# A change to a kernel

A Trainium2 kernel in Tile. Each change is traced through the code before it is run; then its result is given, and at the end why.

## The inputs

From the reference program:

~~~python
D_MODEL = 2048
BATCH = 1
SEQ = 256
DEPTH = 1
DEC_BATCH = 8
DEC_SEQ = 4
PAST_LEN = 2048
PAGE_SIZE = 128
D_MIX = D_MODEL
D_CONV = D_MIX // 2
N_CONV_HEADS = 4
D_POOL = D_MIX - D_CONV
N_POOL_GROUPS = 4
POOL_GROUP_W = D_POOL // N_POOL_GROUPS
POOL_WINDOWS = (2, 4, 8, 16)
POOL_MAX = 16
CONV_W = 31
D_FF = 4 * D_MODEL
D_IN = 2 * D_CONV + D_POOL
EPS = 1e-6
kernel_name = "hymba_style_conformer_conv_multiscale_pool_decoder_step"
_drawn_inputs = setup_inputs
def setup_inputs(seed: int = 0) -> dict:
    key = jax.random.key(seed)
    ks = jax.random.split(key, 20)
    n = jax.random.normal
    f32 = jnp.float32
    return {
        "x_prompt": n(ks[0], (BATCH, SEQ, D_MODEL), f32),
        "x_sample": n(ks[1], (DEC_BATCH, DEC_SEQ, D_MODEL), f32),
        "state_conv": 0.5 * n(ks[2], (DEPTH, DEC_BATCH, CONV_W - 1, D_CONV), f32),
        "state_pool": n(ks[3], (DEPTH, DEC_BATCH, POOL_MAX - 1, D_POOL), f32),
        "norm1_g": 1.0 + 0.02 * n(ks[4], (DEPTH, D_MODEL), f32),
        "w_in": n(ks[5], (DEPTH, D_MODEL, D_IN), f32) * D_MODEL ** -0.5,
        "b_in": 0.02 * n(ks[6], (DEPTH, D_IN), f32),
        "conv_w": n(ks[7], (DEPTH, CONV_W, D_CONV), f32) * CONV_W ** -0.5,
        "conv_b": 0.02 * n(ks[8], (DEPTH, D_CONV), f32),
        "ln_g": 1.0 + 0.02 * n(ks[9], (DEPTH, D_CONV), f32),
        "ln_b": 0.02 * n(ks[10], (DEPTH, D_CONV), f32),
        "pool_w": n(ks[11], (DEPTH, N_POOL_GROUPS, POOL_GROUP_W, POOL_GROUP_W), f32) * POOL_GROUP_W ** -0.5,
        "pool_scale": 1.0 + 0.1 * n(ks[12], (DEPTH, D_POOL), f32),
        "w_out": n(ks[13], (DEPTH, D_MIX, D_MODEL), f32) * D_MIX ** -0.5,
        "norm2_g": 1.0 + 0.02 * n(ks[14], (DEPTH, D_MODEL), f32),
        "w_ff1": n(ks[15], (DEPTH, D_MODEL, D_FF), f32) * D_MODEL ** -0.5,
        "w_ff2": n(ks[16], (DEPTH, D_FF, D_MODEL), f32) * D_FF ** -0.5,
        "norm_f": 1.0 + 0.02 * n(ks[17], (D_MODEL,), f32),
    }
def setup_inputs(seed=0):
    import zlib
    import numpy as np
    out = dict(_drawn_inputs(seed))
    spreads = {}
    factors = {'conv_b': 3.792, 'ln_g': 6.448, 'ln_b': 7.948, 'norm2_g': 3.435, 'norm_f': 2.812}
    for name, (base, spread) in spreads.items():
        noise = np.random.default_rng([zlib.crc32(name.encode()), seed]).standard_normal(out[name].shape)
        drawn = base * np.exp(spread * noise) if base else spread * noise
        out[name] = __import__('jax').numpy.asarray(drawn.astype(out[name].dtype))
    for name, factor in factors.items():
        out[name] = (out[name] * factor).astype(out[name].dtype)
    return out
~~~

## The kernel

This version passes the check below.

~~~python
from contextlib import ExitStack, contextmanager
import concourse.bass as bass
import concourse.tile as tile
from concourse import mybir
from concourse._compat import with_exitstack
from concourse.masks import make_identity
F32 = mybir.dt.float32
F32R = mybir.dt.float32r
AF = mybir.ActivationFunctionType
ALU = mybir.AluOpType
AX = mybir.AxisListType
PSUM = bass.MemoryType.PSUM
P = 128
D = 2048
SEQ = 256
NB, NS = 8, 4
T = SEQ + NB * NS
TB = T // 3
DC = DP = 1024
DFF = 8192
CW = 31
CH = CW - 1
PH = 15
EPS = 1e-6
KT = D // P
N8 = DC // P
WINDOWS = (2, 4, 8, 16)
FCH = 2048
US = CH + NS
UO = CH + SEQ
UL = UO + NB * US
ZS = PH + NS
ZO = PH + SEQ
ZL = ZO + NB * ZS
LATER = 1000000
VEC = (("norm1_g", 16), ("b_in", 24), ("conv_b", 8), ("ln_g", 8), ("ln_b", 8), ("pool_scale", 8), ("norm2_g", 16), ("norm_f", 16))
OFF, NV = {}, 0
for _k, _n in VEC:
    OFF[_k] = NV
    NV += _n
CWO = NV
NV += N8 * CW
@with_exitstack
def trunk_kernel(ctx: ExitStack, tc: tile.TileContext, io):
    nc = tc.nc
    const = ctx.enter_context(tc.tile_pool(name="const", bufs=1))
    rowp = ctx.enter_context(tc.tile_pool(name="rowp", bufs=4))
    wraw = ctx.enter_context(tc.tile_pool(name="wraw", bufs=3))
    wspl = ctx.enter_context(tc.tile_pool(name="wspl", bufs=4))
    actp = ctx.enter_context(tc.tile_pool(name="actp", bufs=64))
    tmpp = ctx.enter_context(tc.tile_pool(name="tmpp", bufs=8))
    prdp = ctx.enter_context(tc.tile_pool(name="prdp", bufs=2))
    acc = ctx.enter_context(tc.tile_pool(name="acc", bufs=4, space=PSUM))
    cvp = ctx.enter_context(tc.tile_pool(name="cvp", bufs=2, space=PSUM))
    msp = ctx.enter_context(tc.tile_pool(name="msp", bufs=2, space=PSUM))
    seen = {}
    def nm(s):
        seen[s] = seen.get(s, 0) + 1
        return f"{s}{seen[s]}"
    @contextmanager
    def later(by=LATER):
        tc.cur_priority += by
        yield
        tc.cur_priority -= by
    def row(name):
        return rowp.tile([P, T], F32, name=nm(name), tag="row")
    def act(name, dt=F32R):
        return actp.tile([P, T], dt, name=nm(name), tag="act")
    def tmp(name, n=T):
        return tmpp.tile([P, n], F32, name=nm(name), tag="tmp", padded_shape=[P, ZL])
    def ms(name, n=512):
        return msp.tile([P, n], F32, name=nm(name), tag="ms", padded_shape=[P, 512])
    def f32(t):
        return t[:].bitcast(F32)
    def samples(ap, n):
        return ap.rearrange("p (b t) -> p b t", t=n)
    vec = const.tile([P, NV], F32, name="vec")
    xT = const.tile([P, KT, T], F32, name="xT")
    u_all = const.tile([P, N8, UL], F32, name="u_all")
    z_all = const.tile([P, N8, ZL], F32, name="z_all")
    def v(key, j):
        return vec[:, OFF[key] + j : OFF[key] + j + 1]
    def load(src):
        raw = wraw.tile([P, 8, 256], F32, name=nm("wr"), tag="wr")
        nc.sync.dma_start(raw, src)
        return raw
    w_in = io["w_in"][0].rearrange("(k p) n -> p k n", p=P)
    def pair_src(i, k0, n):
        return w_in[:, k0 : k0 + n, 0 : 2 * DC].rearrange("p k (s c q) -> p k s c q", s=2, q=P)[:, :, :, i, :]
    def load_pair(i, kb, pieces=1, between=()):
        raw = wraw.tile([P, 8, 2, P], F32, name=nm("wr"), tag="wr")
        n = 8 // pieces
        for a in range(pieces):
            for s in range(2):
                nc.sync.dma_start(raw[:, a * n : (a + 1) * n, s, :], pair_src(i, 8 * kb + a * n, n)[:, :, s, :])
            if a < len(between):
                between[a]()
        return raw[:].rearrange("p k s q -> p k (s q)")
    nc.sync.dma_start(vec, io["vec"])
    def load_x(q):
        nc.sync.dma_start(xT[:, 4 * q : 4 * q + 4, :], io["xT"][:, 4 * q : 4 * q + 4, :])
    load_x(0)
    raw0 = load_pair(0, 0, 2, (lambda: load_x(1), lambda: load_x(2)))
    raw1 = load_pair(0, 1, 2, (lambda: load_x(3),))
    ident = const.tile([TB, TB], F32, name="ident")
    make_identity(nc, ident)
    ones = const.tile([P, P], F32, name="ones")
    nc.vector.memset(ones, 1.0)
    rcnt = const.tile([P, PH], F32, name="rcnt")
    for t in range(PH):
        nc.gpsimd.memset(rcnt[:, t : t + 1], 1.0 / (t + 1))
    nc.gpsimd.memset(u_all[:, :, 0:CH], 0.0)
    nc.gpsimd.memset(z_all[:, :, 0:PH], 0.0)
    def rsqrt_rows(total, scale):
        pt = ms("pt", 3)
        for j in range(3):
            nc.tensor.matmul(pt[:TB, j : j + 1], total[:, j * TB : (j + 1) * TB], ones[:, 0:1], start=True, stop=True)
        s = [const.tile([TB, 3], F32, name=nm("st")) for _ in range(4)]
        nc.vector.tensor_scalar(s[0], pt[:TB, 0:3], scale, EPS, op0=ALU.mult, op1=ALU.add)
        nc.scalar.activation(s[1], s[0], AF.Sqrt)
        nc.vector.reciprocal(s[2], s[1])
        nc.vector.tensor_tensor(s[3], s[2], s[2], op=ALU.mult)
        nc.vector.scalar_tensor_tensor(out=s[3], in0=s[3], scalar=-0.5, in1=s[0], op0=ALU.mult, op1=ALU.mult)
        nc.vector.scalar_tensor_tensor(out=s[2], in0=s[3], scalar=1.5, in1=s[2], op0=ALU.add, op1=ALU.mult)
        dg = tmp("dg")
        for j in range(3):
            nc.vector.tensor_scalar(dg[:TB, j * TB : (j + 1) * TB], ident, s[2][:, j : j + 1], None, op0=ALU.mult)
        pr = ms("pr")
        nc.tensor.matmul(pr[:, :T], ones[:TB, :], dg[:TB, :], start=True, stop=True)
        return pr
    turn = {"n": 0}
    def split(raw, share=0):
        parts = []
        for h in range(2):
            hi = wspl.tile([P, 4, 256], F32R, name=nm("whi"), tag="whi")
            lo = wspl.tile([P, 4, 256], F32R, name=nm("wlo"), tag="wlo")
            src = raw[:, 4 * h : 4 * h + 4, :]
            nc.scalar.copy(hi, src)
            turn["n"] += share
            if turn["n"] >= 8:
                turn["n"] -= 8
                eng = nc.gpsimd
            else:
                eng = nc.vector
            eng.tensor_tensor(lo, src, f32(hi), op=ALU.subtract)
            parts.append((hi, lo))
        def get(k, m):
            hi, lo = parts[k // 4]
            return hi[:, k % 4, m * P : (m + 1) * P], lo[:, k % 4, m * P : (m + 1) * P]
        return get
    def gemm(banks, gets, rhs, m_outer=False):
        n = len(rhs)
        order = [(k, m) for k in range(n) for m in range(len(banks))]
        if m_outer:
            order.sort(key=lambda km: km[1])
        for k, m in order:
            (xh, xl), b = rhs[k], banks[m][:, :T]
            wh, wl = gets[k // 8](k % 8, m)
            nc.tensor.matmul(b, wh, xh, start=k == 0, stop=False)
            nc.tensor.matmul(b, wh, xl, start=False, stop=False)
            nc.tensor.matmul(b, wl, xh, start=False, stop=k == n - 1)
    def bank2():
        return [acc.tile([P, 512], F32, name=nm("ac"), tag="ac") for _ in range(2)]
    hx = []
    for k in range(KT):
        hh, hl = act("hh"), act("hl")
        nc.scalar.activation(hh, xT[:, k, :], AF.Copy, scale=v("norm1_g", k))
        nc.vector.scalar_tensor_tensor(out=hl, in0=xT[:, k, :], scalar=v("norm1_g", k), in1=f32(hh), op0=ALU.mult, op1=ALU.subtract)
        hx.append((hh, hl))
    SH = 3
    gets0 = [split(raw0, SH), split(raw1, SH)]
    ssx = row("ssx")
    sq4 = prdp.tile([P, 2, T], F32, name=nm("sq4"), tag="prd", padded_shape=[P, 2, 496])
    for q in range(8):
        if q == 0:
            nc.gpsimd.tensor_tensor(sq4, xT[:, 0:2, :], xT[:, 0:2, :], op=ALU.mult)
        else:
            sq = prdp.tile([P, 2, T], F32, name=nm("sqx"), tag="prd", padded_shape=[P, 2, 496])
            nc.scalar.activation(sq, xT[:, 2 * q : 2 * q + 2, :], AF.Square)
            nc.gpsimd.tensor_tensor(sq4, sq4, sq, op=ALU.add)
    nc.gpsimd.tensor_tensor(ssx, sq4[:, 0, :], sq4[:, 1, :], op=ALU.add)
    rb = row("rb")
    cs = []
    sum_c = row("sum_c")
    for i in range(N8):
        gets = gets0 if i == 0 else [split(load_pair(i, kb), SH) for kb in range(2)]
        if i == 0:
            nc.sync.dma_start(u_all[:, :, UO:UL], io["hist_c"])
        if i == 4:
            nc.sync.dma_start(z_all[:, :, ZO:ZL], io["hist_p"])
        bk = bank2()
        gemm(bk, gets, hx)
        if i == 0:
            nc.scalar.copy(rb, rsqrt_rows(ssx, 1.0 / D)[:, :T])
        up = u_all[:, i, 0:UO]
        us = samples(u_all[:, i, UO:UL], US)
        ta, tg = tmp("ta"), tmp("tg")
        nc.vector.tensor_tensor(tg, bk[1][:, :T], rb, op=ALU.mult)
        nc.vector.tensor_tensor(ta, bk[0][:, :T], rb, op=ALU.mult)
        nc.scalar.activation(tg, tg, AF.Sigmoid, bias=v("b_in", 8 + i))
        for out, a, b in ((up[:, CH:UO], ta[:, :SEQ], tg[:, :SEQ]), (us[:, :, CH:US], samples(ta[:, SEQ:T], NS), samples(tg[:, SEQ:T], NS))):
            nc.vector.scalar_tensor_tensor(out=out, in0=a, scalar=v("b_in", i), in1=b, op0=ALU.add, op1=ALU.mult)
        c = act("c", F32)
        with later():
            pc = cvp.tile([P, SEQ], F32, name=nm("pc"), tag="cv", padded_shape=[P, 512])
            cwv = vec[:, CWO + i * CW : CWO + (i + 1) * CW]
            nc.vector.tensor_scalar(pc, up[:, 0:SEQ], cwv[:, 0:1], v("conv_b", i), op0=ALU.mult, op1=ALU.add)
            for w in range(1, CW):
                dst = pc if w < CW - 1 else c[:, 0:SEQ]
                nc.vector.scalar_tensor_tensor(out=dst, in0=up[:, w : w + SEQ], scalar=cwv[:, w : w + 1], in1=pc, op0=ALU.mult, op1=ALU.add)
            prd = prdp.tile([P, NB, NS, CW], F32, name=nm("prd"), tag="prd", padded_shape=[P, NB, NS, CW])
            for t in range(NS):
                nc.gpsimd.tensor_tensor(prd[:, :, t, :], us[:, :, t : t + CW], cwv[:, None, :].to_broadcast([P, NB, CW]), op=ALU.mult)
            cso = c[:, SEQ:T]
            nc.vector.tensor_reduce(samples(cso, NS), prd, axis=AX.X, op=ALU.add)
            nc.scalar.activation(cso, cso, AF.Identity, bias=v("conv_b", i))
            if i == 0:
                nc.gpsimd.tensor_copy(sum_c, c)
            else:
                nc.gpsimd.tensor_tensor(sum_c, sum_c, c, op=ALU.add)
        cs.append(c)
    with later(2 * LATER):
        nc.gpsimd.dma_start(io["u_out"], u_all[:, :, UO - CH : UL])
    order = (3, 2, 1, 0)
    dd = {}
    for g in order:
        gets = []
        for kb in range(2):
            c0 = 2 * DC + g * 256
            gets.append(split(load(w_in[:, 8 * kb : 8 * kb + 8, c0 : c0 + 256]), SH))
        bk = bank2()
        gemm(bk, gets, hx)
        for m in range(2):
            i = 2 * g + m
            z = z_all[:, i, :]
            zs = samples(z[:, ZO:ZL], ZS)
            tz = tmp("tz")
            nc.vector.tensor_tensor(tz, bk[m][:, :T], rb, op=ALU.mult)
            nc.scalar.activation(z[:, PH:ZO], tz[:, 0:SEQ], AF.Identity, bias=v("b_in", 16 + i))
            nc.scalar.activation(zs[:, :, PH:ZS], samples(tz[:, SEQ:T], NS), AF.Identity, bias=v("b_in", 16 + i))
            s, w = z, 1
            while w < WINDOWS[g]:
                s2 = tmp("s", ZL)
                nc.gpsimd.tensor_tensor(s2[:, 2 * w - 1 :], s[:, 2 * w - 1 :], s[:, w - 1 : ZL - w], op=ALU.add)
                s, w = s2, 2 * w
            d = tmp("d")
            ss = samples(s[:, ZO:ZL], ZS)
            nc.vector.scalar_tensor_tensor(out=d[:, 0:SEQ], in0=s[:, PH:ZO], scalar=1.0 / w, in1=z[:, PH:ZO], op0=ALU.mult, op1=ALU.subtract)
            nc.vector.scalar_tensor_tensor(
                out=samples(d[:, SEQ:T], NS), in0=ss[:, :, PH:], scalar=1.0 / w, in1=zs[:, :, PH:], op0=ALU.mult, op1=ALU.subtract
            )
            e = tmp("e", PH)
            nc.gpsimd.tensor_tensor(e[:, 0 : w - 1], s[:, PH : PH + w - 1], rcnt[:, 0 : w - 1], op=ALU.mult)
            nc.gpsimd.tensor_tensor(d[:, 0 : w - 1], e[:, 0 : w - 1], z[:, PH : PH + w - 1], op=ALU.subtract)
            dh, dl = act("dh"), act("dl")
            nc.scalar.copy(dh, d)
            nc.vector.tensor_tensor(dl, d, f32(dh), op=ALU.subtract)
            dd[i] = (dh, dl)
    with later(2 * LATER):
        nc.gpsimd.dma_start(io["z_out"], z_all[:, :, ZO - PH : ZL])
    getp = split(load(io["pool_w"][0].rearrange("g (k p) e -> p (g k) e", p=P)), SH)
    mixp = {}
    for g in order:
        bk = bank2()
        gemm(bk, [lambda k, m, g=g: getp(2 * g + k, m)], [dd[2 * g], dd[2 * g + 1]])
        for m in range(2):
            i = 2 * g + m
            mh, ml = act("ph"), act("pl")
            nc.scalar.activation(mh, bk[m][:, :T], AF.Copy, scale=v("pool_scale", i))
            nc.vector.scalar_tensor_tensor(out=ml, in0=bk[m][:, :T], scalar=v("pool_scale", i), in1=f32(mh), op0=ALU.mult, op1=ALU.subtract)
            mixp[i] = (mh, ml)
    w_out = io["w_out"][0].rearrange("(k p) n -> p k n", p=P)
    korder = [2 * g + m for g in order for m in range(2)]
    for g in range(8):
        get = split(load(w_out[:, 8:16, g * 256 : (g + 1) * 256]), SH)
        bk = bank2()
        gemm(bk, [lambda k, m, get=get: get(korder[k], m)], [mixp[k] for k in korder])
        for m in range(2):
            nc.vector.tensor_tensor(xT[:, 2 * g + m, :], xT[:, 2 * g + m, :], bk[m][:, :T], op=ALU.add)
    pmean = ms("pmean")
    nc.tensor.matmul(pmean[:, :T], ones, sum_c, start=True, stop=True)
    mean = row("mean")
    nc.scalar.mul(mean, pmean[:, :T], 1.0 / DC)
    ssc = row("ssc")
    for i in range(N8):
        nc.vector.tensor_tensor(cs[i], cs[i], mean, op=ALU.subtract)
        if i == 0:
            nc.scalar.activation(ssc, cs[i], AF.Square)
        else:
            q = tmp("q")
            nc.scalar.activation(q, cs[i], AF.Square)
            nc.vector.tensor_tensor(ssc, ssc, q, op=ALU.add)
    rl = rsqrt_rows(ssc, 1.0 / DC)
    mixc = []
    for i in range(N8):
        n = tmp("n")
        nc.vector.tensor_tensor(n, cs[i], rl[:, :T], op=ALU.mult)
        mh, ml = act("mh"), act("ml")
        cc = tmp("cc")
        nc.scalar.activation(cc, n, AF.Silu, bias=v("ln_b", i), scale=v("ln_g", i))
        nc.scalar.copy(mh, cc)
        nc.gpsimd.tensor_tensor(ml, cc, f32(mh), op=ALU.subtract)
        mixc.append((mh, ml))
    x1 = []
    ss2 = row("ss2")
    for g in range(8):
        get = split(load(w_out[:, 0:8, g * 256 : (g + 1) * 256]))
        bk = bank2()
        gemm(bk, [get], mixc)
        for m in range(2):
            k = 2 * g + m
            xk = xT[:, k, :]
            nc.vector.tensor_tensor(xk, xk, bk[m][:, :T], op=ALU.add)
            ah, al = act("ah"), act("al")
            nc.scalar.activation(ah, xk, AF.Copy, scale=v("norm2_g", k))
            nc.vector.scalar_tensor_tensor(out=al, in0=xk, scalar=v("norm2_g", k), in1=f32(ah), op0=ALU.mult, op1=ALU.subtract)
            x1.append((ah, al))
            if k == 0:
                nc.scalar.activation(ss2, xk, AF.Square)
            else:
                q = tmp("q")
                nc.scalar.activation(q, xk, AF.Square)
                nc.gpsimd.tensor_tensor(ss2, ss2, q, op=ALU.add)
    r2 = row("r2")
    w1 = io["w_ff1"][0].rearrange("(k p) n -> p k n", p=P)
    w2 = io["w_ff2"][0].rearrange("(k p) n -> p k n", p=P)
    ssf = row("ssf")
    for ch in range(DFF // FCH):
        fx = []
        for g in range(FCH // 256):
            c0 = ch * FCH + g * 256
            gets = [split(load(w1[:, 8 * kb : 8 * kb + 8, c0 : c0 + 256])) for kb in range(2)]
            bk = bank2()
            gemm(bk, gets, x1)
            if ch == 0 and g == 0:
                nc.scalar.copy(r2, rsqrt_rows(ss2, 1.0 / D)[:, :T])
            for m in range(2):
                t = tmp("t")
                nc.vector.scalar_tensor_tensor(out=t, in0=bk[m][:, :T], scalar=0.0, in1=r2, op0=ALU.max, op1=ALU.mult)
                f = tmp("f")
                nc.scalar.activation(f, t, AF.Square)
                fh, fl = act("fh"), act("fl")
                nc.scalar.copy(fh, f)
                nc.vector.tensor_tensor(fl, f, f32(fh), op=ALU.subtract)
                fx.append((fh, fl))
        last = ch == DFF // FCH - 1
        for g in range(8):
            k0 = ch * KT
            gets = [split(load(w2[:, k0 + 8 * kb : k0 + 8 * kb + 8, g * 256 : (g + 1) * 256])) for kb in range(2)]
            bk = bank2()
            gemm(bk, gets, fx, m_outer=last and g == 7)
            for m in range(2):
                k = 2 * g + m
                xk = xT[:, k, :]
                nc.vector.tensor_tensor(xk, xk, bk[m][:, :T], op=ALU.add)
                if last:
                    if k == 0:
                        nc.scalar.activation(ssf, xk, AF.Square)
                    else:
                        q = tmp("q")
                        nc.scalar.activation(q, xk, AF.Square)
                        nc.vector.tensor_tensor(ssf, ssf, q, op=ALU.add)
                    nc.scalar.activation(xk, xk, AF.Copy, scale=v("norm_f", k))
    rf = rsqrt_rows(ssf, 1.0 / D)
    for k0, n in ((0, 2), (2, 4), (6, 4), (10, 4), (14, 2)):
        xk = xT[:, k0 : k0 + n, :]
        nc.vector.tensor_tensor(xk, xk, rf[:, None, :T].to_broadcast([P, n, T]), op=ALU.mult)
        nc.sync.dma_start(io["yT"][:, k0 : k0 + n, :], xk)
def kernel(**inputs):
    import numpy as np
    import concourse.bacc as _bacc
    import concourse.tile as _tile
    from concourse import mybir as _mybir
    from concourse.bass_utils import run_bass_kernel_spmd as _run
    a = {k: np.asarray(x) for k, x in inputs.items()}
    def cols(x):
        return x.reshape(-1, P).T
    def history(x, room):
        h = x.shape[1]
        x = np.pad(x, ((0, 0), (0, NS), (0, 0))).reshape(NB, room, N8, P)
        return x.transpose(3, 2, 0, 1).reshape(P, N8, NB * room)
    conv_w = a["conv_w"][0].reshape(CW, N8, P).transpose(2, 1, 0).reshape(P, N8 * CW)
    x = np.concatenate([a["x_prompt"].reshape(SEQ, D), a["x_sample"].reshape(NB * NS, D)])
    arrays = {
        "vec": np.concatenate([cols(a[k].reshape(-1)) for k, _ in VEC] + [conv_w], axis=1),
        "xT": x.T.reshape(KT, P, T).transpose(1, 0, 2),
        "hist_c": history(a["state_conv"][0], US),
        "hist_p": history(a["state_pool"][0], ZS),
        **{k: a[k] for k in ("w_in", "pool_w", "w_out", "w_ff1", "w_ff2")},
    }
    arrays = {f"in_{k}": np.ascontiguousarray(x) for k, x in arrays.items()}
    outs = {"yT": (P, KT, T), "u_out": (P, N8, UL - UO + CH), "z_out": (P, N8, ZL - ZO + PH)}
    nc = _bacc.Bacc("TRN2", target_bir_lowering=False, num_devices=1)
    io = {k[3:]: nc.dram_tensor(k, x.shape, _mybir.dt.from_np(x.dtype), kind="ExternalInput").ap() for k, x in arrays.items()}
    for k, shape in outs.items():
        io[k] = nc.dram_tensor(f"out_{k}", shape, F32, kind="ExternalOutput").ap()
    with _tile.TileContext(nc) as tc:
        trunk_kernel(tc, io)
    r = _run(nc, [arrays], core_ids=[0]).results[0]
    y = r["out_yT"].transpose(1, 0, 2).reshape(D, T).T
    def state(x, h):
        x = x.transpose(2, 1, 0).reshape(-1, N8 * P)
        return x[None, None, :h], x[h:].reshape(1, NB, h + NS, N8 * P)[:, :, NS:]
    cp, cs = state(r["out_u_out"], CH)
    pp, ps = state(r["out_z_out"], PH)
    return tuple(np.ascontiguousarray(o) for o in (y[:SEQ].reshape(1, SEQ, D), y[SEQ:].reshape(NB, NS, D), cp, pp, cs, ps))
~~~

## The check

Each version is built for the chip and then run in the instruction-level simulator with its race detector on. The run must end, and the outputs must be finite and agree with the reference within bounds. A version can fail by a data race, a semaphore race, a deadlock, NaN or inf, wrong values, a read of memory that it has not written, or a refusal by the build. The simulator fills memory that was never written with NaN and refuses most reads of bytes that still belong to an earlier tile. Tile gives a tile its slot at its first write; tiles of one tag take their slots in the order in which the code first writes them, while other ready work may be reordered; a deadlock over slots is found when the kernel is built.

## Change 1, to the kernel above

~~~diff
--- before.py
+++ after.py
@@ -47,7 +47,7 @@
     rowp = ctx.enter_context(tc.tile_pool(name="rowp", bufs=4))
     wraw = ctx.enter_context(tc.tile_pool(name="wraw", bufs=3))
     wspl = ctx.enter_context(tc.tile_pool(name="wspl", bufs=4))
-    actp = ctx.enter_context(tc.tile_pool(name="actp", bufs=64))
+    actp = ctx.enter_context(tc.tile_pool(name="actp", bufs=56))
     tmpp = ctx.enter_context(tc.tile_pool(name="tmpp", bufs=8))
     prdp = ctx.enter_context(tc.tile_pool(name="prdp", bufs=2))
     acc = ctx.enter_context(tc.tile_pool(name="acc", bufs=4, space=PSUM))
@@ -64,8 +64,8 @@
         tc.cur_priority -= by
     def row(name):
         return rowp.tile([P, T], F32, name=nm(name), tag="row")
-    def act(name, dt=F32R):
-        return actp.tile([P, T], dt, name=nm(name), tag="act")
+    def act(name, **kw):
+        return actp.tile([P, T], F32R, name=nm(name), **(kw or {"tag": "act"}))
     def tmp(name, n=T):
         return tmpp.tile([P, n], F32, name=nm(name), tag="tmp", padded_shape=[P, ZL])
     def ms(name, n=512):
@@ -167,7 +167,7 @@
         nc.scalar.activation(hh, xT[:, k, :], AF.Copy, scale=v("norm1_g", k))
         nc.vector.scalar_tensor_tensor(out=hl, in0=xT[:, k, :], scalar=v("norm1_g", k), in1=f32(hh), op0=ALU.mult, op1=ALU.subtract)
         hx.append((hh, hl))
-    SH = 3
+    SH = 5
     gets0 = [split(raw0, SH), split(raw1, SH)]
     ssx = row("ssx")
     sq4 = prdp.tile([P, 2, T], F32, name=nm("sq4"), tag="prd", padded_shape=[P, 2, 496])
@@ -200,7 +200,7 @@
         nc.scalar.activation(tg, tg, AF.Sigmoid, bias=v("b_in", 8 + i))
         for out, a, b in ((up[:, CH:UO], ta[:, :SEQ], tg[:, :SEQ]), (us[:, :, CH:US], samples(ta[:, SEQ:T], NS), samples(tg[:, SEQ:T], NS))):
             nc.vector.scalar_tensor_tensor(out=out, in0=a, scalar=v("b_in", i), in1=b, op0=ALU.add, op1=ALU.mult)
-        c = act("c", F32)
+        c = actp.tile([P, T], F32, name=nm("c"), tag="c", bufs=8)
         with later():
             pc = cvp.tile([P, SEQ], F32, name=nm("pc"), tag="cv", padded_shape=[P, 512])
             cwv = vec[:, CWO + i * CW : CWO + (i + 1) * CW]
@@ -311,7 +311,8 @@
             k = 2 * g + m
             xk = xT[:, k, :]
             nc.vector.tensor_tensor(xk, xk, bk[m][:, :T], op=ALU.add)
-            ah, al = act("ah"), act("al")
+            kw = {"tag": "c", "bufs": 8} if k >= 12 else {}
+            ah, al = act("ah", **kw), act("al", **kw)
             nc.scalar.activation(ah, xk, AF.Copy, scale=v("norm2_g", k))
             nc.vector.scalar_tensor_tensor(out=al, in0=xk, scalar=v("norm2_g", k), in1=f32(ah), op0=ALU.mult, op1=ALU.subtract)
             x1.append((ah, al))
~~~

### Trace

**Step 1. The hunks in order.**
- `actp` goes from `bufs=64` to `bufs=56`, which is the default slot count of tag `act`.
- `act(name, **kw)` loses its dtype parameter. It makes F32R tiles under tag `act`, or under whatever tag and bufs `kw` names.
- `SH` goes from 3 to 5. In `split`, this sets how many `lo` subtractions go to `nc.gpsimd`. It touches tags `whi` and `wlo`.
- `c` becomes an F32 tile of tag `c` with 8 slots in `actp`.
- In the loop that builds `x1`, `ah` and `al` for k >= 12 go to tag `c`. That is k = 12..15, eight tiles.

**Step 2. Space and shapes.** Every `actp` tile is [128, 288] at 4 bytes, so 1152 B per partition. Before there were 64 slots under one tag, and now there are 56 + 8 = 64 slots under two. The total is unchanged. F32 and F32R are the same size, so tag `c` has one slot size. Both users of tag `c` pass `bufs` 8, so the count is consistent.

**Step 3. Is any caller of `act` left with a positional dtype?** The calls are `act("hh")`, `act("hl")`, `act("dh")`, `act("dl")`, `act("ph")`, `act("pl")`, `act("mh")`, `act("ml")`, `act("fh")`, `act("fl")` and the two with `**kw`. The only one that passed F32 was `act("c", F32)`, and it is replaced. With an empty `kw`, `kw or {"tag": "act"}` yields the tag. With k >= 12 it yields `tag="c", bufs=8`. The per-tile `bufs` argument is a builder feature that no printed line of the old kernel uses. The Trainium skill does not say whether it exists, so a small doubt remains.

**Step 4. Tag `act`, the first 64 allocations.** `hx` takes 32 slots (1..32). `dd` takes 16 more, making at most 48 with all of `hx`, because `gemm(bk, gets, hx)` runs until the trip g=0 of the z loop. 48 <= 56 holds. `mixp` takes 16: the first 8 use slots 49..56, and the ninth needs a released one. Which tile can release? The last reader of `hx` is the z gemm for g=0. It needs only `hx`, weights and banks, and it depends on no `mixp` tile. Thus 32 slots come free and the ninth `mixp` tile gets one.

**Step 5. `mixc` and the first part of `x1`.** `mixc` takes 16 tiles. At worst, 16 `mixp` and 16 `dd` tiles are still held, which gives 48. Then `x1` for k = 0..11 takes 24. The live set is 16 `mixc` + 24 = 40, plus `mixp` if not yet drained, which is 56 at most. The last `mixp` readers are the first eight w_out gemms. They wait on no `mixc` or `x1` slot, so they drain in any case.

**Step 6. `fx`, the tight place.** In chunk 0, 24 `x1` tiles stay in tag `act` and `fx` needs 2 × 2 × 8 = 32. 24 + 32 = 56, exactly the slot count. Does anything else stay live? `mixc` is last read by `gemm(bk, [get], mixc)` at g=7. That gemm comes before the first ff1 gemm, which needs all of `x1` up to k=15, and it needs no `fx` slot. So all 16 `mixc` slots are released, and the 32nd `fl` finds a slot.

In chunk 1, the first `fh` needs a tile of the old `fx`. Its last readers are the w2 gemms of chunk 0, and they end with g=7. Their inputs are old `fx`, weights from `wspl` and `acc` banks, and the banks are emptied by the add into `xk`. None of these waits on a new `fh`. The ff1 gemm of chunk 1 itself needs only `x1`, banks and weights. While `fh` waits, `t` and `f` occupy `tmp` slots, and no w2 add of chunk 0 before the last chunk takes a `tmp`. Chunks 2 and 3 repeat this. In the last chunk, `q` tiles of tag `tmp` come after all `t` and `f`, whose readers have finished with the last `fx` writes. The count closes with nothing to spare and no cycle.

**Step 7. Tag `c`.** Eight `c` tiles, i = 0..7, take eight slots with no release. Each is first written inside `with later()`, by the last conv tap into `c[:, 0:SEQ]` or by the reduce into `cso`. The ninth allocation is `ah` of k=12, and it reuses the slot of `cs[0]`. Is `cs[0]` finished? Its readers are the `sum_c` op, the mean subtraction, the Square, and `nc.vector.tensor_tensor(n, cs[i], rl[:, :T], op=ALU.mult)`. `ah` of k=12 needs `xk` from the gemm of g=6, which reads all of `mixc`. All of `mixc` follows from `n` of i = 0..7. Every `cs` reader therefore precedes it by data, and Tile's release adds the wait. The eight tiles then live to the end of ff1 in chunk 3, and no seventeenth tile of tag `c` exists.

**Step 8. Does the split of tags upset order?** Formerly `c` stood between `hx` and `dd` in one tag, so `dd` followed the delayed conv writes. Now `dd` may go earlier and the conv work may slip later. Its consumers are `sum_c` and the `ssc` loop. The conv uses `cvp` (two banks that only it holds), `prd` (free once `sq4` and `sqx` have been read) and `u_all`, which nothing overwrites. The `tmp` tiles `q`, `n` and `cc` come after those of the z loop and wait only on conv results. The conv takes no `tmp` slot, so no loop over slots arises.

**Step 9. Dtype of the matmul operands.** `x1` tiles in tag `c` are still F32R, written by `nc.scalar.activation(ah, ...)` and the `scalar_tensor_tensor` into `al`. The earlier F32 content of the slot is fully overwritten, since both write all 288 columns. `f32(ah)` reads what ScalarE just wrote. `c` remains F32 as before.

**Step 10. `SH = 5`.** The counter runs 5, 10→2, 7, 12→4, 9→1, 6, 11→3, 8→0, so five in eight subtractions go to GpSimd. It stays below 8 after each call, so a single `-= 8` suffices. Calls without share keep it below 8 and use VectorE. The operands are `lo`, `raw` and `hi`, all in SBUF, so the rule that GpSimd has no PSUM access is kept. Each `lo` half is written by one engine into its own tile. The neighbours on GpSimd are the `sq4` chain and the `prd` products. `ssx` waits on ScalarE squares only, and gemm 0 needs `gets0`, which is emitted before the chain. The engine carries more load, but no wait goes backward. The subtraction of `hi` from its source has the same value on either engine to fp32 precision.

**Step 11. Weighing.** No fault has been found. The riskiest new access is the write of `ah` at k=12 into the slot of `cs[0]`, closed by the `n` multiply that every `mixc` tile depends on. Next is the exact fit 24 + 32 = 56, closed by the last `mixc` gemm preceding all `fx` tiles. The forecast is a pass, with residual doubt over the slots and the per-tile `bufs`.

Verdict before the run: it passes the check (chance of passing: 92 in 100).

### Result

The version passed the check.

## Why change 1 passed

A near version deadlocked:

~~~text
DeadlockException: Deadlock detected!
Tile fh13_4469 (needed by I-4471, InstTensorCopy from kernel.py::344) is waiting for a slot of tag 'act' of pool 'actp' (bufs=56); all of that tag's slots are held by ah10_3285, ah11_3353, ah12_3361, ah13_3429, ah14_3437, ah15_3505, ah16_3513, ah1_2975, ah2_2981, ah3_3049, ah4_3057, ah5_3125, ah6_3133, ah7_3201, ah8_3209, ah9_3277, al10_3286, al11_3354, al12_3362, al13_3430, al14_3438, al15_3506, al16_3514, al1_2976, al2_2982, al3_3050, al4_3058, al5_3126, al6_3134, al7_3202, al8_3210, al9_3278, fh10_4209, fh11_4335, fh12_4343, fh1_3665, fh2_3673, fh3_3799, fh4_3807, fh5_3933, fh6_3941, fh7_40 [cut]
[cut]
~~~

From that version to this one:

~~~diff
--- before.py
+++ after.py
@@ -65,6 +65,6 @@
     def row(name):
         return rowp.tile([P, T], F32, name=nm(name), tag="row")
-    def act(name):
-        return actp.tile([P, T], F32R, name=nm(name), tag="act")
+    def act(name, **kw):
+        return actp.tile([P, T], F32R, name=nm(name), **(kw or {"tag": "act"}))
     def tmp(name, n=T):
         return tmpp.tile([P, n], F32, name=nm(name), tag="tmp", padded_shape=[P, ZL])
@@ -79,5 +79,4 @@
     u_all = const.tile([P, N8, UL], F32, name="u_all")
     z_all = const.tile([P, N8, ZL], F32, name="z_all")
-    c_all = const.tile([P, N8, T], F32, name="c_all")
     def v(key, j):
         return vec[:, OFF[key] + j : OFF[key] + j + 1]
@@ -202,5 +201,5 @@
         for out, a, b in ((up[:, CH:UO], ta[:, :SEQ], tg[:, :SEQ]), (us[:, :, CH:US], samples(ta[:, SEQ:T], NS), samples(tg[:, SEQ:T], NS))):
             nc.vector.scalar_tensor_tensor(out=out, in0=a, scalar=v("b_in", i), in1=b, op0=ALU.add, op1=ALU.mult)
-        c = c_all[:, i, :]
+        c = actp.tile([P, T], F32, name=nm("c"), tag="c", bufs=8)
         with later():
             pc = cvp.tile([P, SEQ], F32, name=nm("pc"), tag="cv", padded_shape=[P, 512])
@@ -313,5 +312,6 @@
             xk = xT[:, k, :]
             nc.vector.tensor_tensor(xk, xk, bk[m][:, :T], op=ALU.add)
-            ah, al = act("ah"), act("al")
+            kw = {"tag": "c", "bufs": 8} if k >= 12 else {}
+            ah, al = act("ah", **kw), act("al", **kw)
             nc.scalar.activation(ah, xk, AF.Copy, scale=v("norm2_g", k))
             nc.vector.scalar_tensor_tensor(out=al, in0=xk, scalar=v("norm2_g", k), in1=f32(ah), op0=ALU.mult, op1=ALU.subtract)
~~~

The tightest place is `fx` in the first chunk of the feed-forward. Every `x1` tile stays live until the last ff1 gemm. `fx` then adds 8 trips × 2 halves × 2 tiles = 32, all read by w2 gemms that come after them.

With `kw = {"tag": "c", "bufs": 8} if k >= 12 else {}`, only 12 × 2 = 24 of the 32 `x1` tiles hold slots of tag `act`. The sum is 24 + 32 = 56, which is `bufs=56`. The other eight take the tag `c` slots. There the old `c` tiles are finished, because `ah` at k=12 needs a gemm over all `mixc`, and each `mixc` tile comes from a `tensor_tensor(n, cs[i], ...)`.

The near version called `act("ah"), act("al")` for every k. Its message lists `ah1` to `ah16` and `al1` to `al16` as holders, 32 slots, which leaves 24. `fh1` to `fh12` and `fl1` to `fl12` would fill them, so the 25th tile, `fh13`, finds none; the list is cut after `fh7_40`. No slot frees, since the w2 gemms need the whole of `fx` and later ff1 gemms still read `x1`.

The rule is in the code and the message: tiles live at once under one tag may not exceed its `bufs`.

The trace in hindsight. The forecast was right. Step 6 decided it: 24 + 32 = 56, with `mixc` drained before the first `fx` tile; step 7 closed the reuse of tag `c`. Three slips change nothing. Step 6 says "the 32nd `fl` finds a slot": a chunk has 16 `fl` tiles, and the 32nd `fx` tile is the 16th `fl`. Step 7's list, "Its readers are the `sum_c` op, the mean subtraction, the Square, and", omits the Identity activation that reads `cso`; it precedes the subtraction by data. Step 10 says that `ssx` waits on ScalarE squares only, but the chain starts from the GpSimd product of `xT` at q = 0; its list of GpSimd neighbours also leaves out the `sum_c` ops and the window sums of the z loop, and none of these waits on a later split. Step 3 left the per-tile `bufs` argument to a guess; the pass shows that the builder takes it. The pass also settles the slot doubt of step 11 for the build and simulator. A run on a chip: not run.

To carry over. When a change cuts a tag's `bufs` or moves tiles to another tag, add up under each tag all tiles live at the widest point (here `x1` plus a whole `fx`), and check that the borrowed slots' old readers precede the new writes by data.
